# A change to a kernel

A Trainium2 kernel in Tile. Each change is traced through the code before it is run; then its result is given, and at the end why.

## The inputs

From the reference program:

~~~python
D_MODEL = 1024
BATCH = 1
SEQ = 512
DEPTH = 1
DEC_BATCH = 1
DEC_SEQ = 32
PAST_LEN = 128
CHUNK = 64
PLE_DIM = 256
M_HEADS = 4
M_INNER = 2 * D_MODEL
M_HD = M_INNER // M_HEADS
CONV_W = 4
H_EXPAND = 128
H_WIDTH = D_MODEL
H_HEADS = H_WIDTH // H_EXPAND
IN_SIZES = (M_INNER, M_INNER, M_INNER, M_HEADS, M_HEADS, H_WIDTH, H_WIDTH, H_WIDTH, H_WIDTH, D_MODEL, D_MODEL)
N_IN = 3 * M_INNER + 2 * M_HEADS + 4 * H_WIDTH + 2 * D_MODEL
EPS = 1e-6
kernel_name = 'mlstm_hgrn2_gated_stream_step'
_drawn_inputs = setup_inputs
def setup_inputs(seed: int = 0) -> dict:
    key = jax.random.key(seed)
    ks = jax.random.split(key, 32)
    nrm = lambda k, s, sc: jax.random.normal(k, s, jnp.float32) * sc
    return {
        'x_prompt': nrm(ks[0], (BATCH, SEQ, D_MODEL), 1.0),
        'x_sample': nrm(ks[1], (DEC_BATCH, DEC_SEQ, D_MODEL), 1.0),
        'state_conv': nrm(ks[2], (DEPTH, DEC_BATCH, CONV_W - 1, M_INNER), 1.0),
        'state_mlstm_C': nrm(ks[3], (DEPTH, DEC_BATCH, M_HEADS, M_HD, M_HD), 0.05),
        'state_mlstm_n': nrm(ks[4], (DEPTH, DEC_BATCH, M_HEADS, M_HD), 0.05),
        'state_mlstm_m': nrm(ks[5], (DEPTH, DEC_BATCH, M_HEADS), 1.0),
        'state_hgrn': nrm(ks[6], (DEPTH, DEC_BATCH, H_HEADS, H_EXPAND, H_EXPAND), 0.1),
        'p_prompt': nrm(ks[7], (DEPTH, BATCH, SEQ, PLE_DIM), 1.0),
        'p_sample': nrm(ks[8], (DEPTH, DEC_BATCH, DEC_SEQ, PLE_DIM), 1.0),
        'norm_g': 1.0 + nrm(ks[9], (DEPTH, D_MODEL), 0.1),
        'w_in': nrm(ks[10], (DEPTH, D_MODEL, N_IN), D_MODEL ** -0.5),
        'b_ig': nrm(ks[11], (DEPTH, M_HEADS), 0.1),
        'b_fg': jnp.linspace(3.0, 6.0, M_HEADS)[None, :] + nrm(ks[12], (DEPTH, M_HEADS), 0.1),
        'conv_w': nrm(ks[13], (DEPTH, CONV_W, M_INNER), CONV_W ** -0.5),
        'conv_b': nrm(ks[14], (DEPTH, M_INNER), 0.02),
        'w_qm': nrm(ks[15], (DEPTH, M_HEADS, M_HD, M_HD), M_HD ** -0.5),
        'w_km': nrm(ks[16], (DEPTH, M_HEADS, M_HD, M_HD), M_HD ** -0.5),
        'mnorm_g': 1.0 + nrm(ks[17], (DEPTH, M_INNER), 0.1),
        'm_skip': 1.0 + nrm(ks[18], (DEPTH, M_INNER), 0.1),
        'w_brm': nrm(ks[19], (DEPTH, M_INNER, D_MODEL), M_INNER ** -0.5),
        'hgrn_lb': nrm(ks[20], (DEPTH + 1, H_WIDTH), 0.1),
        'hnorm_g': 1.0 + nrm(ks[21], (DEPTH, H_WIDTH), 0.1),
        'w_brh': nrm(ks[22], (DEPTH, H_WIDTH, D_MODEL), H_WIDTH ** -0.5),
        'w_out': nrm(ks[23], (DEPTH, D_MODEL, D_MODEL), D_MODEL ** -0.5),
        'w_ple': nrm(ks[24], (DEPTH, PLE_DIM, D_MODEL), PLE_DIM ** -0.5),
        'w_pg': nrm(ks[25], (DEPTH, D_MODEL, D_MODEL), D_MODEL ** -0.5),
        'final_g': 1.0 + nrm(ks[26], (D_MODEL,), 0.1),
    }
def setup_inputs(seed=0):
    import zlib
    import numpy as np
    out = dict(_drawn_inputs(seed))
    spreads = {}
    factors = {'state_hgrn': 8.0, 'm_skip': 3.442}
    for name, (base, spread) in spreads.items():
        noise = np.random.default_rng([zlib.crc32(name.encode()), seed]).standard_normal(out[name].shape)
        drawn = base * np.exp(spread * noise) if base else spread * noise
        out[name] = __import__('jax').numpy.asarray(drawn.astype(out[name].dtype))
    for name, factor in factors.items():
        out[name] = (out[name] * factor).astype(out[name].dtype)
    return out
~~~

## The kernel

This version passes the check below. Parts that the changes do not touch are left out, as marked.

~~~python
from contextlib import ExitStack
import numpy as np
import concourse.bass as bass
import concourse.tile as tile
from concourse import mybir
from concourse._compat import with_exitstack
F32 = mybir.dt.float32
F32R = mybir.dt.float32r
I32 = mybir.dt.int32
U8 = mybir.dt.uint8
AF = mybir.ActivationFunctionType
ALU = mybir.AluOpType
P = 128
D = 1024
KD = D // P
NS = 32
NP = 512
T = NS + NP
TH = T // 2
MH = 4
HD = 512
KH = HD // P
HH = 8
NB = NP // P
VW = HD + 4
VH = VW // 2
EPS = 1e-6
NEG = -1e30
HB = NP // 2 + NS
LEVELS = (1, 2, 4, 8, 16, 32, 64)
GAP = 12
STEPS = (2, 3, 3, 3, 3, 3, 3)
SLOT = 550
NSLOT = 27
NEVAC = 17
NRAWBUF = 3
WQ = 256
BRCONV = 2
WARM = 8
U3AT = 1
GATED = 2
LASTBR = 2
WSPLIT = 256
TAIL = (5, 4)
V_FG, V_CW, V_CB, V_MG, V_SK, V_LB, V_HG, V_CS, V_GV = 0, 8, 72, 88, 104, 120, 136, 144, 192
NV = 195
@with_exitstack
def hybrid_step(ctx: ExitStack, tc: tile.TileContext, a, o):
    nc = tc.nc
    V, S, G, PE = nc.vector, nc.scalar, nc.gpsimd, nc.tensor
    cp = ctx.enter_context(tc.tile_pool(name="cp", bufs=1))
    wp = ctx.enter_context(tc.tile_pool(name="wp", bufs=3))
    sp = ctx.enter_context(tc.tile_pool(name="sp", bufs=NSLOT))
    tp = ctx.enter_context(tc.tile_pool(name="tp", bufs=2))
    pd = ctx.enter_context(tc.tile_pool(name="pd", bufs=2, space=bass.MemoryType.PSUM))
    pa = ctx.enter_context(tc.tile_pool(name="pa", bufs=2, space=bass.MemoryType.PSUM))
    dr = ctx.enter_context(tc.tile_pool(name="dr", bufs=1, space=bass.MemoryType.DRAM))
    def slot(name, dt=F32):
        return sp.tile([P, SLOT], dt, tag="s", name=name)
    def eslot(name, dt=F32):
        return sp.tile([P, SLOT], dt, tag="e", name=name, bufs=NEVAC)
    def small(name, shape, dt=F32, bufs=2, tag=None):
        return tp.tile(shape, dt, tag=tag or name, name=name, bufs=bufs)
    def two(ap):
        return ap.rearrange("p (a b) -> p a b", a=2)
    def pdense(name):
        return pd.tile([P, 2, 512], F32, tag="d", name=name)
    def paux(name):
        return pa.tile([P, 2, 512], F32, tag="a", name=name)
    def split(src, name):
        hi, lo = slot(name + "h", F32R), slot(name + "l", F32R)
        S.copy(hi[:, :T], src)
        V.tensor_tensor(lo[:, :T], src, hi[:, :T].bitcast(F32), ALU.subtract)
        return hi, lo
    def weight(src, name, cols=1024, eng=V):
        raw = wp.tile([P, 1024], F32, tag="wr", name=name + "r", bufs=NRAWBUF)
        nc.sync.dma_start(raw[:, :cols], src)
        hi = wp.tile([P, 1024], F32R, tag="wh", name=name + "h")
        lo = wp.tile([P, 1024], F32R, tag="wl", name=name + "l")
        for c in range(0, cols, WSPLIT):
            c = slice(c, min(c + WSPLIT, cols))
            S.copy(hi[:, c], raw[:, c])
            eng.tensor_tensor(lo[:, c], raw[:, c], hi[:, c].bitcast(F32), ALU.subtract)
        return hi, lo
    def dense(w, off, step, m, xs, name, cut=TH, ps=None):
        ps = pdense(name) if ps is None else ps
        n = len(xs)
        halves = (slice(0, cut), slice(cut, T))
        for k, (xh, xl) in enumerate(xs):
            for j, (ww, xx) in enumerate(((w[0], xh), (w[0], xl), (w[1], xh))):
                for b, c in enumerate(halves):
                    PE.matmul(
                        ps[:m, b, : c.stop - c.start],
                        ww[:, off + k * step : off + k * step + m],
                        xx[:, c],
                        start=(k == 0 and j == 0),
                        stop=(k == n - 1 and j == 2),
                    )
        return ps[:m, :, :TH] if cut == TH else ps
    def rsqrt(y, v, p, n, iters=3):
        t = small("rsq_t", [P, 8], I32)
        u = small("rsq_u", [P, 8])
        V.tensor_scalar(t[:p, :n], v.bitcast(I32), 1, None, ALU.logical_shift_right)
        V.tensor_scalar(y.bitcast(I32), t[:p, :n], -1, 0x5F3759DF, ALU.mult, ALU.add)
        for _ in range(iters):
            V.tensor_tensor(u[:p, :n], y, y, ALU.mult)
            V.scalar_tensor_tensor(u[:p, :n], u[:p, :n], -0.5, v, ALU.mult, ALU.mult)
            V.scalar_tensor_tensor(y, u[:p, :n], 1.5, y, ALU.add, ALU.mult)
    vec = cp.tile([P, NV], F32, name="vec")
    def pick(out, op, base, chan, step, keep, fill):
        G.memset(out, keep)
        G.affine_select(
            out=out, in_=out, compare_op=op, fill=fill, base=base, pattern=[[step, P]], channel_multiplier=chan
        )
    NF = 3
    xt, wf = [], []
    def load(k):
        t = eslot(f"x{k}")
        nc.sync.dma_start(t[:, : T + 1], a["xT"][k])
        xt.append(t)
        if k % 2 == 0:
            wf.append([wp.tile([P, 1024], F32, tag="wr", name=f"wf{k}r", bufs=NRAWBUF)])
        nc.sync.dma_start(wf[-1][0][:, k % 2 * NF * P : (k % 2 + 1) * NF * P], a["w_first"][k])
    for k in range(KD - 2):
        load(k)
        if k == 3:
            nc.sync.dma_start(vec, a["vec"])
    gv = vec[:MH, V_GV : V_GV + 3]
    ident = cp.tile([P, P], F32, name="ident")
    pick(ident, ALU.not_equal, 0, 1, -1, 0.0, 1.0)
    ones = cp.tile([P, 2], F32, name="ones")
    G.memset(ones, 1.0)
    zero4 = cp.tile([P, 4], F32, name="zero4")
    G.memset(zero4, 0.0)
    one4 = cp.tile([P, 4], F32, name="one4")
    G.memset(one4, 0.0)
    G.memset(one4[:, 0:1], 1.0)
    def vcol(i):
        return vec[:, i : i + 1]
    def rms_cols(acc, blocks, name, pc=None):
        pc = pc or paux(name + "pc")
        n = len(blocks)
        st = small("rms_s", [P, 8])
        V.memset(st[:, :n], 1.0)
        for i, (t0, m) in enumerate(blocks):
            PE.matmul(pc[:m, 0, 2 * i : 2 * i + 2], acc[:, t0 : t0 + m], ones, start=True, stop=True)
        i = 0
        while i < n:
            j = i
            while j < n and blocks[j][1] == blocks[i][1]:
                j += 1
            m = blocks[i][1]
            V.tensor_scalar(st[:m, i:j], pc[:m, 0, 2 * i : 2 * j : 2], 1.0 / D, EPS, ALU.mult, ALU.add)
            i = j
        r = small("rms_r", [P, 8])
        rsqrt(r[:, :n], st[:, :n], P, n)
        return r
    def bcast(out, r, i, m):
        PE.matmul(out, r[:m, i : i + 1].to_broadcast([m, P]), ident[:m, :m], start=True, stop=True)
    def conv_in(ft, acc, raw):
        ub = eslot(f"ub{ft}")
        G.tensor_copy(ub[:, 0:3], vec[:, V_CS + 3 * ft : V_CS + 3 * ft + 3])
        G.tensor_copy(ub[:, 35:38], zero4[:, 0:3])
        for d, s_, c in (
            (ub[:, 3:35], acc[:, 0, :NS], slice(0, NS)),
            (ub[:, 38 : 38 + TH - NS], acc[:, 0, NS:TH], slice(NS, TH)),
            (ub[:, 38 + TH - NS : 550], acc[:, 1, :], slice(TH, T)),
        ):
            if raw:
                V.tensor_tensor(d, s_, rb[:, c], ALU.mult)
            else:
                S.copy(d, s_)
        return ub
    def conv_scale(ub):
        for d, c in ((slice(3, 35), slice(0, NS)), (slice(38, 550), slice(NS, T))):
            V.tensor_tensor(ub[:, d], ub[:, d], rb[:, c], ALU.mult)
    sq = []
    x0 = []
    xs = []
    def steps(ps, w, ks, off=0, step=P, m=P):
        for k in ks:
            for j, (ww, xx) in enumerate(((w[0], x0[k][0]), (w[0], x0[k][1]), (w[1], x0[k][0]))):
                for b in range(2):
                    PE.matmul(
                        ps[:m, b, :TH],
                        ww[:, off + k * step : off + k * step + m],
                        xx[:, b * TH : (b + 1) * TH],
                        start=(k == 0 and j == 0),
                        stop=(k == KD - 1 and j == 2),
                    )
    uo = cp.tile([P, 16, 2, 3], F32, name="uo")
    ya = [cp.tile([P, T], F32, name=f"ya{f}") for f in range(KD)]
    st8 = [dict(ub=[], cc=[], cs=[], vt=[], z=[]) for _ in range(MH)]
    cmask = cp.tile([P, P], F32, name="cmask")
    pick(cmask, ALU.is_ge, 0, -1, 1, 0.0, NEG)
    anti = cp.tile([P, P], F32, name="anti")
    pick(anti, ALU.not_equal, 1 - P, 1, 1, 0.0, 1.0)
    cmask3 = cp.tile([3 * NS, NS], F32, name="cmask3")
    vone = cp.tile([3 * NS, 4], F32, name="vone")
    for i in range(3):
        G.tensor_copy(cmask3[i * NS : (i + 1) * NS], cmask[:NS, :NS])
        G.tensor_copy(vone[i * NS : (i + 1) * NS], (one4, zero4, one4)[i][:NS])
    tri = cp.tile([P, 2, P], F32, name="tri")
    pick(tri[:, 0, :], ALU.is_gt, 0, 1, -1, 1.0, 0.0)
    pick(tri[:, 1, :], ALU.is_gt, 0, -1, 1, 1.0, 0.0)
    sxt = cp.tile([P, P], F32, name="sxt")
    lmask = cp.tile([P, len(LEVELS), HB], U8, name="lmask")
    def stream(todo):
        w = weight(a["w_in"][todo[0][0]], f"wi{todo[0][0]}") if todo else None
        for i, (u, cut, then) in enumerate(todo):
            nxt = weight(a["w_in"][todo[i + 1][0]], f"wi{todo[i + 1][0]}") if i + 1 < len(todo) else None
            ps = pdense(f"d{u}")
            halves = (slice(0, cut), slice(cut, T))
            for k, (xh, xl) in enumerate(xs):
                for j, (ww, xx) in enumerate(((w[0], xh), (w[0], xl), (w[1], xh))):
                    for b, c in enumerate(halves):
                        PE.matmul(
                            ps[:, b, : c.stop - c.start],
                            ww[:, k * P : (k + 1) * P],
                            xx[:, c],
                            start=(k == 0 and j == 0),
                            stop=(k == KD - 1 and j == 2),
                        )
                if k == KD - 1:
                    then(ps[:, :, :TH] if cut == TH else ps)
                    w = nxt
                yield
    class Pump:
        def __init__(self, todo):
            self.rest, self.done = stream(todo), 0
        def to(self, n):
            while self.done < n:
                next(self.rest, None)
                self.done += 1
        def run(self, chain):
            for n in chain:
                self.to(self.done + n)
        def end(self):
            for _ in self.rest:
                pass
    def conv_first(ft, ub):
        G.tensor_copy(uo[:, ft, 0, :], ub[:, 547:550])
        G.tensor_copy(uo[:, ft, 1, :], ub[:, 32:35])
        cv = slot(f"cv{ft}")
        S.activation(cv[:, :547], ub[:, :547], AF.Identity, scale=vcol(V_CW + 4 * ft), bias=vcol(V_CB + ft))
        return cv
    def conv_rest(ft, ub, cv):
        for j in range(1, 4):
            V.scalar_tensor_tensor(
                cv[:, :547], ub[:, j : j + 547], vcol(V_CW + 4 * ft + j), cv[:, :547], ALU.mult, ALU.add
            )
    def conv_silu(ft, cv):
        c = slot(f"c{ft}")
        S.activation(c[:, :NS], cv[:, :NS], AF.Silu)
        S.activation(c[:, NS:T], cv[:, 35:547], AF.Silu)
        return c
    def conv(h):
        t = st8[h]
        ft = h * KH + len(t["cc"])
        ub = t["ub"][len(t["cc"])]
        cv = conv_first(ft, ub)
        conv_rest(ft, ub, cv)
        c = conv_silu(ft, cv)
        t["cc"].append(c)
        t["cs"].append(split(c[:, :T], f"cs{ft}"))
    def fill(h):
        def value(f, acc):
            t = eslot(f"vt{h}{f}")
            S.copy(two(t[:, :T]), acc)
            st8[h]["vt"].append(t)
        def gate(f, acc):
            z = eslot(f"z{h}{f}")
            act = S.activation(two(z[:, :T]), acc, AF.Silu)
            st8[h]["z"].append((z, act))
        def inner(f, acc):
            st8[h + 1]["ub"].append(conv_in((h + 1) * KH + f, acc, False))
            if 0 < f < BRCONV:
                conv(h + 1)
        todo = []
        if h:
            todo += [(16 + h * KH + f, TH, lambda acc, f=f: value(f, acc)) for f in range(KH)]
        todo += [(32 + h * KH + f, TH, lambda acc, f=f: gate(f, acc)) for f in range(KH)]
        if h + 1 < MH:
            todo += [((h + 1) * KH + f, TH, lambda acc, f=f: inner(f, acc)) for f in range(KH)]
        return todo
    def stage_gates(fg, ig):
        e, bl, *rr, m, em = (t[:MH] for t in ya)
        lf = wl = e
        nm = m
        ct = tp.tile([P, T + NS], F32, tag="bc", name="rst")
        rst = ct[:MH, :T]
        ct = tp.tile([P, T + NS], F32, tag="bc", name="d0")
        d0 = ct[:MH, :T]
        S.activation(fg, fg, AF.Identity, bias=gv[:, 1:2])
        yield
        V.scalar_tensor_tensor(e, fg, -1.0, fg, ALU.mult, ALU.min)
        S.activation(e, e, AF.Exp)
        S.activation(e, e, AF.Ln, bias=1.0)
        yield
        V.scalar_tensor_tensor(lf, fg, 0.0, e, ALU.min, ALU.subtract)
        G.memset(rst, 1.0)
        G.memset(rst[:, 0:1], 0.0)
        G.memset(rst[:, NS:T:P], 0.0)
        V.tensor_tensor_scan(bl, rst, lf, 0.0, ALU.mult, ALU.add)
        V.scalar_tensor_tensor(rr[0], ig, gv[:, 0:1], bl, ALU.add, ALU.subtract)
        G.memset(d0, 0.0)
        ble = lambda b: bl[:, NS + b * P + P - 1 : NS + b * P + P]
        for b in range(1, NB):
            V.tensor_copy(d0[:, NS + b * P : NS + b * P + 1], ble(b - 1))
        V.tensor_tensor_scan(m[:, :NS], d0[:, :NS], rr[0][:, :NS], gv[:, 2:3], ALU.add, ALU.max)
        V.tensor_tensor_scan(m[:, NS:], d0[:, NS:], rr[0][:, NS:], 0.0, ALU.add, ALU.max)
        V.tensor_tensor(em, bl, m, ALU.add)
        mo = small("mo", [MH, 2])
        V.tensor_copy(mo[:, 0:1], em[:, T - 1 : T])
        V.tensor_copy(mo[:, 1:2], em[:, NS - 1 : NS])
        for i in range(1, NB):
            for b in range(NB - i):
                c = slice(NS + b * P, NS + (b + 1) * P)
                V.tensor_scalar(rr[i][:, c], rr[i - 1][:, c], ble(b + i - 1), None, ALU.add)
        wir = small("wir", [MH, NS], bufs=1)
        V.tensor_scalar(nm, m, -1.0, None, ALU.mult)
        yield
        S.activation(em, em, AF.Exp, scale=-1.0)
        S.activation(wir, nm[:, :NS], AF.Exp, bias=gv[:, 2:3])
        for b in range(NB):
            c = slice(NS + b * P, NS + (b + 1) * P)
            S.activation(wl[:, c], rr[NB - 1 - b][:, c], AF.Exp, bias=nm[:, T - 1 : T])
        S.activation(wl[:, :NS], rr[0][:, :NS], AF.Exp, bias=nm[:, NS - 1 : NS])
        nm_d = dr.tile([MH, T + NS], F32, name="nm_d")
        nc.scalar.dma_start(nm_d[:, :T], nm)
        nc.scalar.dma_start(nm_d[:, T:], wir)
        nc.scalar.dma_start(o["m"], mo)
        r3s = []
        r3t = small("r3", [MH, 3, 3 * NS], bufs=1, tag="kws")
        for i, r in enumerate((rr[0], wl, em)):
            r3 = r3t[:, i]
            G.tensor_copy(
                r3.rearrange("p (o t) -> p o t", o=3), r[:, :NS].rearrange("p (o t) -> p o t", o=1).to_broadcast([MH, 3, NS])
            )
            r3s.append(r3)
        yield nm_d, rr, wl, em, r3s
    def stage_cols(rr, wl, em, r3s):
        pc = paux("cols")
        srcs = [(rr[i], b) for i in range(NB) for b in range(NB - i)] + [(wl, b) for b in range(NB)] + [(em, b) for b in range(NB)]
        for i, (r, b) in enumerate(srcs):
            PE.transpose(pc[:, 0, 4 * i : 4 * i + 4], r[:, NS + b * P : NS + (b + 1) * P], ident[:MH, :MH])
        for i, r in enumerate(r3s):
            PE.transpose(pc[: 3 * NS, 1, 4 * i : 4 * i + 4], r, ident[:MH, :MH])
        col = cp.tile([P, 18, MH], F32, name="col")
        V.tensor_copy(col.rearrange("p a b -> p (a b)"), pc[:, 0, :72])
        cols = cp.tile([3 * NS, 3, MH], F32, name="cols")
        V.tensor_copy(cols.rearrange("p a b -> p (a b)"), pc[: 3 * NS, 1, :12])
        combo = {}
        for i in range(NB):
            for b in range(NB - i):
                combo[(b, b + i)] = len(combo)
        return col, cols, combo
    def stage_decay(h):
        bc = tp.tile([P, T + NS], F32, tag="bc", name=f"bc{h}")
        nc.scalar.dma_start(bc, nm_d[h : h + 1, :].to_broadcast([P, T + NS]))
        d01 = [slot(f"dm{h}0"), slot(f"dm{h}1")]
        d2 = slot(f"dm{h}2")
        dj = [d01[0][:, 0:512], d01[1][:, 0:384], d2[:, 0:256], d2[:, 256:384]]
        ds = d2[: 3 * NS, 384 : 384 + NS]
        for j in range(NB):
            V.tensor_tensor(dj[j][:, :P], bc[:, NS + j * P : NS + (j + 1) * P], cmask, ALU.add)
        V.tensor_tensor(ds, bc[: 3 * NS, :NS], cmask3, ALU.add)
        for j in range(NB):
            for i in range(j, NB):
                d = dj[j][:, (i - j) * P : (i - j + 1) * P]
                src = d if i == j else bc[:, NS + i * P : NS + (i + 1) * P]
                S.activation(d, src, AF.Exp, bias=col[:, combo[(j, i)], h : h + 1])
        S.activation(ds, ds, AF.Exp, bias=cols[:, 0, h : h + 1])
        wi = cp.tile([P, NS], F32, name=f"wi{h}")
        G.tensor_copy(wi, bc[:, T : T + NS])
        st8[h].update(dj=dj, ds=ds, wi=wi)
    def triple(src, name):
        t = small(name, [P, KH, 3, NS], bufs=1)
        for f in range(KH):
            G.tensor_copy(t[:, f], src[f][:, :NS].rearrange("p (o t) -> p o t", o=1).to_broadcast([P, 3, NS]))
        return t.rearrange("p f o t -> p f (o t)")
    def stage_k(h):
        cs = st8[h]["cs"]
        kf, ks = [], []
        for u in range(2):
            w = weight(a["w_km"][h, u], f"wk{h}{u}", eng=V if h else G)
            for f in range(2):
                acc = dense(w, f * P, 256, P, cs, f"k{h}{u}{f}")
                t = eslot(f"kf{h}{u}{f}")
                read = S.mul(two(t[:, :T]), acc, HD**-0.5)
                if u == 0:
                    first = read
                kf.append(t)
                kh, kl = slot(f"kh{h}{u}{f}", F32R), slot(f"kl{h}{u}{f}", F32R)
                V.tensor_copy(kh[:, :NP], t[:, NS:T])
                V.tensor_tensor(kl[:, :NP], t[:, NS:T], kh[:, :NP].bitcast(F32), ALU.subtract)
                ks.append((kh, kl))
        ksm = triple(kf, "ksm")
        st8[h].update(kf=kf, ks=ks, ksm=ksm)
        return first
    def stage_q(h, u):
        t = st8[h]
        if u == 0:
            t.update(qs=[], qf=small("qf", [P, KH * NS]), qw=small("qw", [P, KH, 2, NS], F32R))
        w = weight(a["w_qm"][h, u], f"wq{h}{u}")
        for f in range(2):
            acc = dense(w, f * P, 256, P, t["cs"], f"q{h}{u}{f}")
            i = u * 2 + f
            qh, ql = eslot(f"qh{h}{i}", F32R), eslot(f"ql{h}{i}", F32R)
            read = S.copy(two(qh[:, :T]), acc)
            V.tensor_tensor(two(ql[:, :T]), acc, two(qh[:, :T].bitcast(F32)), ALU.subtract)
            S.copy(t["qf"][:, i * NS : (i + 1) * NS], acc[:, 0, :NS])
            t["qs"].append((qh, ql))
        if u:
            with tc.issue_after(read.ins):
                S.activation(small("silu", [1, 2]), ident[:1, :2], AF.Silu)
    def stage_scores(h):
        dj, ds, wi, ks, ksm, qs, qf, qw = (st8[h][k] for k in ("dj", "ds", "wi", "ks", "ksm", "qs", "qf", "qw"))
        for i in range(KH):
            qt = small("qt", [P, NS])
            G.tensor_tensor(qt, qf[:, i * NS : (i + 1) * NS], wi, ALU.mult)
            G.tensor_copy(qw[:, i, 0], qt)
            G.tensor_tensor(qw[:, i, 1], qt, qw[:, i, 0].bitcast(F32), ALU.subtract)
        sh2, sl2 = slot(f"sh2{h}", F32R), slot(f"sl2{h}", F32R)
        st = []
        for j in range(NB):
            pn = paux(f"sc{h}{j}")
            n = NP - j * P
            for f in range(KH):
                for i, (x, y) in enumerate(((0, 0), (0, 1), (1, 0))):
                    PE.matmul(
                        pn[:, 0, :n],
                        ks[f][x][:, j * P : (j + 1) * P],
                        qs[f][y][:, NS + j * P : T],
                        start=(f == 0 and i == 0),
                        stop=(f == KH - 1 and i == 2),
                    )
            V.tensor_tensor(dj[j], pn[:, 0, :n], dj[j], ALU.mult)
            if j < 2:
                sh, sl = slot(f"sh{h}{j}", F32R)[:, :n], slot(f"sl{h}{j}", F32R)[:, :n]
            else:
                sh, sl = (x[:, (j - 2) * 256 : (j - 2) * 256 + n] for x in (sh2, sl2))
            S.copy(sh, dj[j])
            V.tensor_tensor(sl, dj[j], sh.bitcast(F32), ALU.subtract)
            st.append((sh, sl))
        pn = paux(f"scs{h}")
        for f in range(KH):
            PE.matmul(
                pn[: 3 * NS, 0, :NS],
                ksm[:, f],
                qf[:, f * NS : (f + 1) * NS],
                start=(f == 0),
                stop=(f == KH - 1),
            )
        dss = small("dss", [3 * NS, NS], F32R)
        V.tensor_tensor(ds, pn[: 3 * NS, 0, :NS], ds, ALU.mult)
        V.tensor_copy(dss, ds)
        V.tensor_tensor(dss[2 * NS :], ds[2 * NS :], dss[2 * NS :].bitcast(F32), ALU.subtract)
        st8[h].update(st=st, dss=dss)
    def memory(h, f, kw, vv, pool=paux):
        pn = pool(f"C{h}{f}")
        for b in range(NB):
            for j, (x, y) in enumerate(((0, 0), (0, 1), (1, 0))):
                for g in range(2):
                    PE.matmul(
                        pn[:, g, :VH],
                        kw[b][x][:, f * P : (f + 1) * P],
                        vv[b][y][:, g * VH : (g + 1) * VH],
                        start=(b == 0 and j == 0),
                        stop=(b == NB - 1 and j == 2),
                    )
            if b < NB - 1:
                yield
        co = eslot(f"Co{h}{f}")
        S.copy(two(co[:, :VW]), pn[:, :, :VH])
        nc.sync.dma_start(o["Cp"][h, f], co[:, :VW])
        yield
    kv_d = dr.tile([2 * NB, 2, P, VW], F32, name="kv_d")
    def mchain(h, pump):
        t = st8[h]
        nv = 8 * KH if h else 0
        kf, ksm = t["kf"], t["ksm"]
        kw = []
        for b in range(NB):
            yield 4 if h else 1
            pt = paux(f"kt{h}{b}")
            for f in range(KH):
                PE.transpose(pt[:, 0, f * P : (f + 1) * P], kf[f][:, NS + b * P : NS + (b + 1) * P], ident)
            kh, kl = slot(f"kwh{h}{b}", F32R), slot(f"kwl{h}{b}", F32R)
            wc = col[:, 10 + b, h : h + 1]
            S.mul(kh[:, :HD], pt[:, 0, :], wc)
            V.scalar_tensor_tensor(kl[:, :HD], pt[:, 0, :], wc, kh[:, :HD].bitcast(F32), ALU.mult, ALU.subtract)
            kw.append((kh, kl))
        yield 4 if h else 1
        pt = paux(f"kts{h}")
        for f in range(KH):
            PE.transpose(pt[: 3 * NS, 0, f * P : (f + 1) * P], ksm[:, f], ident)
        kws = small("kws", [3 * NS, HD], F32R, bufs=1)
        wc = cols[:, 1, h : h + 1]
        S.mul(kws, pt[: 3 * NS, 0, :], wc)
        lo = slice(2 * NS, 3 * NS)
        V.scalar_tensor_tensor(kws[lo], pt[lo, 0, :], wc[lo], kws[lo].bitcast(F32), ALU.mult, ALU.subtract)
        c0 = kf
        for f in range(KH):
            nc.sync.dma_start(c0[f][:, :VW], a["C0"][h, f])
        yield max(0, nv - pump.done)
        vt = t["vt"]
        vv = []
        for b in range(NB):
            yield 1
            pt = paux(f"vt{h}{b}")
            for f in range(KH):
                PE.transpose(pt[:, 0, f * P : (f + 1) * P], vt[f][:, NS + b * P : NS + (b + 1) * P], ident)
            vh, vl = slot(f"vh{h}{b}", F32R), slot(f"vl{h}{b}", F32R)
            S.copy(vh[:, :HD], pt[:, 0, :])
            V.tensor_tensor(vl[:, :HD], pt[:, 0, :], vh[:, :HD].bitcast(F32), ALU.subtract)
            G.tensor_copy(vh[:, HD:VW], one4)
            G.tensor_copy(vl[:, HD:VW], zero4)
            vv.append((vh, vl))
        yield 1
        pt = paux(f"vts{h}")
        vsm = triple(vt, "vsm")
        for f in range(KH):
            PE.transpose(pt[: 3 * NS, 0, f * P : (f + 1) * P], vsm[:, f], ident)
        vs = small("vs", [3 * NS, VW], F32R, bufs=1)
        S.copy(vs[:, :HD], pt[: 3 * NS, 0, :])
        G.tensor_copy(vs[:, HD:VW], vone)
        lo = slice(NS, 2 * NS)
        V.tensor_tensor(vs[lo, :HD], pt[lo, 0, :], vs[lo, :HD].bitcast(F32), ALU.subtract)
        yield 4
        if h == MH - 1:
            for b in range(NB):
                for i in range(2):
                    nc.sync.dma_start(kv_d[b, i, :, :HD], kw[b][i][:, :HD].bitcast(F32))
                    nc.sync.dma_start(kv_d[NB + b, i, :, :VW], vv[b][i][:, :VW].bitcast(F32))
        else:
            for f in range(KH):
                for _ in memory(h, f, kw, vv):
                    pass
        st, dss, qw, wi = (t[k] for k in ("st", "dss", "qw", "wi"))
        yb = []
        c0s = []
        for f in range(KH):
            ch, cl = eslot(f"c0h{h}{f}", F32R), eslot(f"c0l{h}{f}", F32R)
            S.copy(ch[:, :VW], c0[f][:, :VW])
            V.tensor_tensor(cl[:, :VW], c0[f][:, :VW], ch[:, :VW].bitcast(F32), ALU.subtract)
            c0s.append((ch, cl))
        stt = small("stat", [P, NB + 1, 2])
        den = small("den", [P, NB + 1])
        emc = small("emc", [P, NB + 1])
        V.memset(stt[:, NB, :], 1.0)
        V.memset(den[:, NB : NB + 1], 1.0)
        V.memset(emc[:, NB : NB + 1], 1.0)
        V.tensor_copy(emc[:, :NB], col[:, 14:18, h])
        V.tensor_copy(emc[:NS, NB : NB + 1], cols[:NS, 2, h : h + 1])
        for i in range(NB + 1):
            pn = paux(f"nm{h}{i}")
            if i < NB:
                p = P
                for j in range(i + 1):
                    for q, (x, y) in enumerate(((0, 0), (0, 1), (1, 0))):
                        for g in range(2):
                            PE.matmul(
                                pn[:, g, :VH],
                                st[j][x][:, (i - j) * P : (i - j + 1) * P],
                                vv[j][y][:, g * VH : (g + 1) * VH],
                                start=(j == 0 and q == 0),
                                stop=(j == i and q == 2),
                            )
            else:
                p = NS
                for g in range(2):
                    v = slice(g * VH, (g + 1) * VH)
                    for f in range(KH):
                        last = f == KH - 1
                        if last:
                            PE.matmul(pn[:NS, g, :VH], dss, vs[:, v], start=False, stop=False)
                        for x, m in ((1, 1), (0, 2)) if last else ((0, 2), (1, 1)):
                            PE.matmul(
                                pn[: m * NS, g, :VH],
                                qw[:, f, :m].rearrange("p o t -> p (o t)"),
                                c0s[f][x][:, v],
                                start=(f == 0 and x == 0),
                                stop=(last and x == 0),
                            )
            y = slot(f"y{h}{i}")
            S.copy(two(y[:p, :VW]), pn[:p, :, :VH])
            if i == NB:
                yl = slot(f"yl{h}")
                S.copy(two(yl[:p, :VW]), pn[NS : 2 * NS, :, :VH])
                V.tensor_tensor(y[:p, :VW], y[:p, :VW], yl[:p, :VW], ALU.add)
            bs = small("bs", [P, 6])
            V.bn_stats(bs[:p], y[:p, :HD])
            V.bn_aggr(stt[:p, i, :], bs[:p])
            V.tensor_copy(den[:p, i : i + 1], y[:p, HD : HD + 1])
            yb.append(y)
        n5 = NB + 1
        V.scalar_tensor_tensor(den, den, -1.0, den, ALU.mult, ALU.max)
        V.tensor_tensor(den, den, emc, ALU.max)
        V.reciprocal(den, den)
        vr, rs = small("vr", [P, n5]), small("rs", [P, n5])
        V.tensor_tensor(vr, stt[:, :, 1], den, ALU.mult)
        V.tensor_tensor(vr, vr, den, ALU.mult)
        V.tensor_scalar(vr, vr, EPS, None, ALU.add)
        rsqrt(rs, vr, P, n5)
        V.tensor_tensor(rs, rs, den, ALU.mult)
        for i in range(n5):
            p = P if i < NB else NS
            V.tensor_scalar(yb[i][:p, :HD], yb[i][:p, :HD], stt[:p, i, 0:1], rs[:p, i : i + 1], ALU.subtract, ALU.mult)
        for f in range(KH):
            yield 1
            pn = paux(f"Cs{h}{f}")
            for g in range(2):
                PE.matmul(
                    pn[:, g, :VH],
                    kws[:, f * P : (f + 1) * P],
                    vs[:, g * VH : (g + 1) * VH],
                    start=True,
                    stop=True,
                )
            V.scalar_tensor_tensor(
                two(c0[f][:, :VW]), two(c0[f][:, :VW]), wi[:, NS - 1 : NS], pn[:, :, :VH], ALU.mult, ALU.add
            )
            nc.sync.dma_start(o["Cs"][h, f], c0[f][:, :VW])
        hs = []
        for f in range(KH):
            yield max(GAP if f == 0 else 1, nv + 8 * (f + 1) - pump.done)
            ft = h * KH + f
            pt = paux(f"yt{ft}")
            for b in range(NB):
                PE.transpose(pt[:, 0, b * P : (b + 1) * P], yb[b][:, f * P : (f + 1) * P], ident)
            PE.transpose(pt[:, 1, :NS], yb[NB][:NS, f * P : (f + 1) * P], ident[:NS, :NS])
            c, (z, act) = t["cc"][f], t["z"][f]
            with tc.issue_after(act.ins):
                S.mul(c[:, :T], c[:, :T], vcol(V_SK + ft))
            g = vcol(V_MG + ft)
            V.scalar_tensor_tensor(c[:, NS:T], pt[:, 0, :], g, c[:, NS:T], ALU.mult, ALU.add)
            V.scalar_tensor_tensor(c[:, :NS], pt[:, 1, :NS], g, c[:, :NS], ALU.mult, ALU.add)
            V.tensor_tensor(c[:, :T], c[:, :T], z[:, :T], ALU.mult)
            hs.append(split(c[:, :T], f"hm{ft}"))
        t["hs"] = hs
    def stage_br(h):
        hs = st8[h]["hs"]
        for u in range(4):
            w = weight(a["w_brm"][h, u], f"wbm{h}{u}")
            for f in range(2):
                acc = dense(w, f * P, 256, P, hs, f"ya{h}{u}{f}")
                y = ya[u * 2 + f]
                if h == 0:
                    S.copy(two(y), acc)
                else:
                    V.tensor_tensor(two(y), acc, two(y), ALU.add)
            if h + 1 < MH and len(st8[h + 1]["cc"]) < KH:
                conv(h + 1)
        st8[h].clear()
    def level_masks():
        V.tensor_copy(sxt[:, 0:1], ya[KD - 1][:, 0:1])
        nc.sync.dma_start(sxt, a["sxt"])
        for i, c in enumerate(LEVELS):
            V.tensor_scalar(
                lmask[:, i, : 2 * P].rearrange("p (b t) -> p b t", b=2),
                sxt.rearrange("p (o t) -> p o t", o=1).to_broadcast([P, 2, P]),
                float(c),
                None,
                ALU.is_ge,
            )
            V.tensor_scalar(lmask[:, i, 2 * P :], sxt[:, :NS], float(c), None, ALU.is_ge)
    with tc.manual_schedule(engines={mybir.EngineType.Activation, mybir.EngineType.DVE, mybir.EngineType.PE}):
        warm = small("warm", [P, P], bufs=1, tag="vsm")
        V.memset(warm, 0.0)
        wps = paux("warm")
        for _ in range(WARM):
            PE.matmul(wps[:, 0, :P], warm, warm, start=True, stop=True)
        acc = [pdense("u0"), pdense("u1")]
        pc = paux("r0pc")
        acc.append(paux("u2"))
        def products(k):
            for f in range(NF):
                steps(acc[f], wf[k // 2][1:], (k,), (k % 2 * NF + f) * P, 0)
        for k in range(KD):
            t = xt[k]
            hi, lo = slot(f"x0h{k}", F32R), slot(f"x0l{k}", F32R)
            g = t[:, T : T + 1]
            S.mul(hi[:, :T], t[:, :T], g)
# ... lines 685 to 687 left out
            if k % 2 == 0:
                w += [wp.tile([P, 1024], F32R, tag="w" + n, name=f"wf{k}{n}") for n in "hl"]
# ... lines 690 to 692 left out
            if k == 1:
                load(KD - 2)
                load(KD - 1)
            sqk = eslot(f"r0q{k}")[:, :T]
            if k in (1, 3, 5, 6, 7):
                S.activation(sqk, t[:, :T], AF.Square)
# ... lines 699 to 719 left out
        steps(acc[3], w3, range(U3AT, KD))
        rb = slot("rb")
        S.copy(rb[:, NS:T], pb[:, 0, :])
        S.copy(rb[:, :NS], pb[:, 1, :NS])
        conv_scale(uin[0])
        def norm(k):
            t = xt[k]
            V.scalar_tensor_tensor(t[:, :T], t[:, :T], t[:, T : T + 1], rb[:, :T], ALU.mult, ALU.mult)
            xh = cp.tile([P, T], F32R, name=f"xh{k}")
            xl = cp.tile([P, T], F32R, name=f"xl{k}")
            S.copy(xh, t[:, :T])
            xs.append((xh, xl))
        def norm_low(k):
            (V if k % 2 else G).tensor_tensor(xs[k][1], xt[k][:, :T], xs[k][0].bitcast(F32), ALU.subtract)
# ... lines 734 to 748 left out
        wv.append(weight(a["w_in"][17], "wv1", eng=G))
        fg = eslot("fg")[:MH, :T]
        ig = eslot("ig")[:MH, :T]
        V.tensor_tensor(two(fg), gp[0:4, :, :TH], two(rb[:MH, :T]), ALU.mult)
        V.tensor_tensor(two(ig), gp[32:36, :, :TH], two(rb[:MH, :T]), ALU.mult)
# ... lines 754 to 756 left out
        def values():
            f = len(pv)
            pv.append(dense(wv[f], 0, P, P, xs if f else x0, f"v{f}"))
            if f + 2 < KH:
                wv.append(weight(a["w_in"][18 + f], f"wv{f + 2}", eng=G))
        def values_out():
            t = eslot(f"vt{len(vt)}")
            if vt:
                S.copy(two(t[:, :T]), pv[len(vt)])
            else:
                V.tensor_tensor(two(t[:, :T]), pv[0], two(rb[:, :T]), ALU.mult)
            vt.append(t)
        def silu():
            f = len(cc)
            cc.append(conv_silu(f, cv[f]))
            hi, lo = slot(f"cs{f}h", F32R), slot(f"cs{f}l", F32R)
            S.copy(hi[:, :T], cc[f][:, :T])
            cs.append((hi, lo))
        def silu_low(f):
            hi, lo = cs[f]
            V.tensor_tensor(lo[:, :T], cc[f][:, :T], hi[:, :T].bitcast(F32), ALU.subtract)
# ... lines 778 to 795 left out
    with tc.manual_schedule(engines={mybir.EngineType.PE}):
        for h in range(MH):
# ... lines 798 to 803 left out
            if h == 0:
                with tc.issue_after(read.ins):
                    *_, (nm_d, *rows) = gates
                    lb, lc = cp.tile([P, HH], F32, name="lb"), cp.tile([P, HH], F32, name="lc")
# ... lines 808 to 832 left out
    NA = NP // 2
    def unrev(t):
        return t[:, HB - 1 :: -1]
    def view(t, off, dims):
        base = t[:, 0:T]
        return bass.AP(base.tensor, base.offset + off, [list(base.ap[0])] + [list(d) for d in dims])
# ... lines 839 to 842 left out
    def units():
        def forget(h, acc):
            lbc, lcc = lb[:, h : h + 1], lc[:, h : h + 1]
            tf, kk = eslot(f"tf{h}"), eslot(f"hk{h}")
            S.activation(unrev(tf), acc[:, 0, :HB], AF.Sigmoid)
            S.activation(tf[:, HB:T], acc[:, 1, :NA], AF.Sigmoid)
            S.activation(unrev(kk), acc[:, 0, :HB], AF.Sigmoid, scale=-1.0)
            S.activation(kk[:, HB:T], acc[:, 1, :NA], AF.Sigmoid, scale=-1.0)
            V.tensor_scalar(tf[:, :T], tf[:, :T], lcc, lbc, ALU.mult, ALU.add)
            V.tensor_scalar(kk[:, :T], kk[:, :T], lcc, None, ALU.mult)
            hs[h].update(tf=tf, kk=kk)
        def query(h, acc):
            tf, kk = hs[h]["tf"], hs[h]["kk"]
            q0, qq, kq = eslot(f"q0{h}"), slot(f"hq{h}"), slot(f"kq{h}")
            S.activation(unrev(q0), acc[:, 0, :HB], AF.Sigmoid)
            S.activation(q0[:, HB:T], acc[:, 1, :NA], AF.Sigmoid)
            V.tensor_tensor(unrev(q0), acc[:, 0, :HB], unrev(q0), ALU.mult)
            V.tensor_tensor(q0[:, HB:T], acc[:, 1, :NA], q0[:, HB:T], ALU.mult)
            V.tensor_tensor(qq[:, :T], q0[:, :T], tf[:, :T], ALU.mult)
            G.tensor_tensor(kq[:, :T], q0[:, :T], kk[:, :T], ALU.mult)
            hs[h].update(q0=q0, qq=qq, kq=kq)
        def value(h, acc):
            ii = eslot(f"hi{h}")
            S.copy(unrev(ii), acc[:, 0, :HB])
            S.copy(ii[:, HB:T], acc[:, 1, :NA])
            hs[h]["ii"] = ii
        def gate(h, acc):
            gg = eslot(f"hg{h}")
            S.activation(two(gg[:, :T]), acc, AF.Sigmoid)
            V.tensor_tensor(two(gg[:, :T]), acc, two(gg[:, :T]), ALU.mult)
            hs[h]["gg"] = gg
        def merge_a(f, acc):
            t = eslot(f"ga{f}")
            S.activation(two(t[:, :T]), acc, AF.Sigmoid)
            V.tensor_tensor(ya[f], ya[f], t[:, :T], ALU.mult)
        def merge_b(f, acc):
            t = eslot(f"gb{f}")
            S.activation(two(t[:, :T]), acc, AF.Sigmoid)
            gbs.append(t)
# ... lines 882 to 889 left out
    def chain(h):
        tf, kk, q0, qq, kq, ii = (hs[h][k] for k in ("tf", "kk", "q0", "qq", "kq", "ii"))
        at = tp.tile([P, HB], F32, tag="bc", name=f"at{h}")
# ... lines 893 to 897 left out
        for li, c in enumerate(LEVELS):
            smp = c < NS
            n = HB if smp else NA
            km = tp.tile([P, NA], F32, tag="vs", name=f"km{h}{c}", bufs=1)
# ... lines 902 to 951 left out
        aa = tp.tile([P, 2, 2, P], F32, tag="kws", name=f"aa{h}", bufs=1)
# ... lines 953 to 962 left out
        kts, its = kit[:, 0], kit[:, 1]
# ... lines 964 to 1009 left out
        hv, hr = small("hv", [P, 5]), small("hr", [P, 5])
# ... lines 1011 to 1025 left out
    def finish(h):
        ov, osb, gg = (hs[h][k] for k in ("ov", "osb", "gg"))
        pt = paux(f"hoT{h}")
        for b, (_, _, j) in enumerate(chunks):
            PE.transpose(pt[:, 0, b * P : (b + 1) * P], ov[:, b * P : (b + 1) * P], ident if j else anti)
        PE.transpose(pt[:, 1, :NS], osb, anti[:NS, P - NS :])
        g = vcol(V_HG + h)
        ob = slot(f"ob{h}")
        V.scalar_tensor_tensor(ob[:, NS:T], pt[:, 0, :], g, gg[:, NS:T], ALU.mult, ALU.mult)
        V.scalar_tensor_tensor(ob[:, :NS], pt[:, 1, :NS], g, gg[:, :NS], ALU.mult, ALU.mult)
        obf.append(ob)
        hs[h].clear()
# ... lines 1038 to 1049 left out
    for k in range(2):
        t = slot(f"p{k}")
        nc.sync.dma_start(t[:, :T], a["pT"][k])
        ps_.append(split(t[:, :T], f"ps{k}"))
    def ple_units(n):
        for f in range(len(ple), len(ple) + n):
            w = weight(a["w_ple"][f], f"wple{f}", cols=2 * P)
            acc = dense(w, 0, P, P, ps_, f"ple{f}")
            t = eslot(f"pleo{f}")
            S.copy(two(t[:, :T]), acc)
            ple.append(t)
# ... lines 1061 to 1085 left out
    def pg_unit(b, f):
# ... lines 1087 to 1089 left out
        for k, (xh, xl) in enumerate(h1s):
            for j, (ww, xx) in enumerate(((w[0], xh), (w[0], xl), (w[1], xh))):
                PE.matmul(
                    ps, ww[:, k * P : (k + 1) * P], xx[:, c], start=(k == 0 and j == 0), stop=(k == KD - 1 and j == 2)
                )
        t = eslot(f"pg{b}{f}")
        S.activation(t[:, :TH], ps, AF.Sigmoid)
        V.tensor_tensor(t[:, :TH], t[:, :TH], ple[f][:, c], ALU.mult)
        V.tensor_tensor(h1[f][:, c], h1[f][:, c], t[:, :TH], ALU.add)
        q = slot(f"r1q{b}{f}")[:, :TH]
        S.activation(q, h1[f][:, c], AF.Square)
        if f:
            V.tensor_tensor(q, q, squares[b], ALU.add)
        squares[b] = q
    def norm_bcast(b, r):
        pb = paux(f"r1pb{b}")
        for i, (t0, m) in enumerate(blocks):
            bcast(pb[:, 0, t0 : t0 + m], r, i, m)
        return pb
    def norm_out(b, pb):
        c = slice(b * TH, (b + 1) * TH)
        for f in range(KD):
            t = h1[f][:, c]
            V.scalar_tensor_tensor(t, t, vcol(V_FG + f), pb[:, 0, :TH], ALU.mult, ALU.mult)
            nc.sync.dma_start(o["y"][f, :, c], t)
    def memories():
        for f in range(KH):
            yield from memory(MH - 1, f, kw, vv, pdense)
# ... lines 1118 to 1140 left out
def _units(w, cols):
    k, f = w.shape
    return np.ascontiguousarray(
        w.reshape(k // P, P, f // cols, cols).transpose(2, 1, 0, 3).reshape(f // cols, P, k // P * cols)
    )
def _chan(v):
    return v.reshape(-1, P).T
def kernel(**inputs):
# ... lines 1149 to 1199 left out
    ins = {k: nc.dram_tensor("in_" + k, v.shape, mybir.dt.from_np(v.dtype), kind="ExternalInput").ap() for k, v in arrays.items()}
    res = {k: nc.dram_tensor("out_" + k, s, F32, kind="ExternalOutput").ap() for k, s in outs.items()}
# ... lines 1202 to 1219 left out
~~~

## The check

Each version is built for the chip and then run in the instruction-level simulator with its race detector on. The run must end, and the outputs must be finite and agree with the reference within bounds. A version can fail by a data race, a semaphore race, a deadlock, NaN or inf, wrong values, a read of memory that it has not written, or a refusal by the build. The simulator fills memory that was never written with NaN and refuses most reads of bytes that still belong to an earlier tile. Tile gives a tile its slot at its first write; tiles of one tag take their slots in the order in which the code first writes them, while other ready work may be reordered; a deadlock over slots is found when the kernel is built.

## Change 1, to the kernel above

~~~diff
--- before.py
+++ after.py
@@ -31,8 +31,8 @@
 GAP = 12
 STEPS = (2, 3, 3, 3, 3, 3, 3)
 SLOT = 550
-NSLOT = 27
-NEVAC = 17
+NSLOT = 26
+NEVAC = 18
 NRAWBUF = 3
 WQ = 256
 BRCONV = 2
@@ -471,7 +471,7 @@
                     )
             if b < NB - 1:
                 yield
-        co = eslot(f"Co{h}{f}")
+        co = slot(f"Co{h}{f}")
         S.copy(two(co[:, :VW]), pn[:, :, :VH])
         nc.sync.dma_start(o["Cp"][h, f], co[:, :VW])
         yield
~~~

### Trace

1. Hunks in order.
 - `NSLOT = 27` to `26`: the tag "s" of `sp` loses one slot of `[P, 550]` fp32.
 - `NEVAC = 17` to `18`: the tag "e" of the same pool gains one slot of the same size.
 - In `memory`, `co = eslot(...)` becomes `co = slot(...)`: the `Co{h}{f}` tile moves from "e" to "s". Its writer `S.copy(two(co[:, :VW]), ...)` and its reader, the DMA to `o["Cp"][h, f]`, keep their form.

2. Space and legality. Before, 27 + 17 = 44 slots; after, 26 + 18 = 44, each 550 × 4 = 2200 bytes per partition. The total does not move. `slot` defaults to F32 as `eslot` does, and VW = 516 fits in 550, so the ScalarE copy out of PSUM and the DMA out of SBUF have the same operand kinds as before.

3. Does tag "e" suffer? It holds one slot more and serves fewer tiles, since only `Co` left. Nothing there is tightened.

4. Does tag "s" suffer? Take h = 0 at `for f in range(KH): for _ in memory(h, f, kw, vv)`, and list the "s" tiles already written whose accesses come later in the code.
 - `cc`: `conv_silu` takes `slot(f"c{ft}")`, four tiles. They are read by `S.mul(c[:, :T], ...)` at the end of `mchain`. All four exist, because `stage_k` contracts over `cs`, which is made from them. Held: 4.
 - `st`: `slot(f"sh{h}{j}")` and `sl` for j = 0, 1 give 4, and `sh2`, `sl2` give 2. The `nm` matmuls read them later. Held: 6.
 - `kw`: `kwh`, `kwl` for b = 0..3 give 8. Each `memory` call reads all four pairs, in columns `f * P`, so the last reader is the f = 3 call. Held: 8.
 - `vv`: `vh`, `vl` for b = 0..3 give 8, read by `memory` and then by `nm`. Held: 8.
 The sum is 26.

5. Might `stage_scores` come after `memory`, so that the 6 are not held yet? Its call is in the left-out lines. However, `st, dss, qw, wi = (t[k] ...)` follows the `memory` loop with no `yield` between, and `memory` is drained in place there. The scores code has therefore been issued before it. The slots of `dj`, `ks` and `cs` may be free by then; they are not in the sum.

6. First trip, f = 0. `pn = paux("C00")` fills over 4 × 3 × 2 matmuls. `S.copy(two(co...), pn...)` is the first write of `Co00`, which asks for a 27th slot where `NSLOT` is 26. With 27 slots it would just have fitted; before the change it drew on "e" anyway.

7. Can one of the 26 be released while the copy is held?
 - `kw` needs the matmuls of f = 1, 2, 3. PE is in `tc.manual_schedule(engines={...PE})`, so it keeps code order. f = 1 can use the second `pa` buffer (`bufs=2`). f = 2 needs the buffer of `C00`, which is released only by the held `S.copy`. The f = 3 reader of `kw` is never reached.
 - `vv` and `st` have their last readers in the `nm` matmuls, later on PE than f = 2.
 - `cc` needs the `yt` transposes and the multiply by `z`, later still, and those depend on `y` tiles.
 None is released.

8. Could reordering help, with `Co00` written before some of the 26? Tiles of one tag are first written in code order, and all 26 stand before `Co00`. Could ScalarE pass it with `y` copies? `y{h}{i}` is also tag "s", later in order, and needs the `nm` matmuls. No freedom is left.

9. Does the pump add or remove holders? For h = 0 the yields up to `memory` total 4 + 1 + 0 + 4 + 1 + 4 = 14 steps, under two units of 8. `conv(h + 1)` from `inner` sits at f = 1, the sixth unit, so it adds none here. It could only raise the count.

10. The last head goes another way: at h = MH - 1 = 3 the tiles go to `kv_d` and `memories()` runs later with `pdense`. Its surroundings are partly left out, but h = 0 is reached first.

11. Weighing. No unordered access, unwritten read or altered value appears; the data path of `Co` is the same. The one fault is in the count: 26 held tiles, a 27th request, and a cycle of `Co00` copy → slot → `kw` release → f = 3 matmuls → `pa` buffer of `C00` → `Co00` copy. It holds on every schedule that keeps PE in code order. The forecast is a deadlock over slots, found when the kernel is built.

Verdict before the run: it deadlocks (chance of passing: 4 in 100).

### Result

The version deadlocked.

~~~text
DeadlockException: Deadlock detected!
Tile stat_5699 (needed by I-5702, InstMemset from kernel.py::551) is waiting for a slot of tag 'stat' (without tag= or offset=, a tile's tag is its name) of pool 'tp' (bufs=2); all of that tag's slots are held by stat_1799, stat_3735.
Tile den_5700 (needed by I-5703, InstMemset from kernel.py::552) is waiting for a slot of tag 'den' (without tag= or offset=, a tile's tag is its name) of pool 'tp' (bufs=2); all of that tag's slots are held by den_1800, den_3736.
Tile emc_5701 (needed by I-5704, InstMemset from kernel.py::553) is waiting for a slot of tag 'emc' (without tag= or offset=, a tile's tag is its name) of pool 'tp' (bufs=2); all of that tag's slots are held by emc_1801, emc_3737.
Tile hv_9743 (needed by I-9745, InstMemset from kernel.py::1011) is waiting for a slot of tag 'hv' (without tag= or offset=, a tile's tag is its name) of pool 'tp' (bufs=2); all of that tag's slots are held by hv_8819, hv_9284.
Tile bc3_6664 (needed by I-6665, InstDMACopy from kernel.py::360) is waiting for a slot of tag 'bc' of pool 'tp' (bufs=2); all of that tag's slots are held by bc1_2736, bc2_4700.
Tile vs_3564 (needed by I-3566, InstTensorCopy from kernel.py::527) is waiting for a slot of tag 'vs' (without tag= or offset=, a tile's tag is its name) of pool 'tp' (bufs=1); all of that tag's slots are held by vs_1641.
Tile Co00_1696 (needed by I-1697, InstTensorCopy from kernel.py::475) is waiting for a slot of tag 's' of pool 'sp' (bufs=26); all of that tag's slots are held by c0_718, c1_794, c2_855, c3_865, kwh00_1475, kwh01_1490, kwh02_1505, kwh03_1520, kwl00_1476, kwl01_1491, kwl02_1506, kwl03_1521, sh00_1401, sh01_1419, sh20_1385, sl00_1402, sl01_1420, sl20_1386, vh00_1555, vh01_1585, vh02_1602, vh03_1619, vl00_1556, vl01_1586, vl02_1603, vl03_1620.
[cut]
~~~

## Why change 1 failed

Another version passed the same check. Against the failing version:

~~~diff
--- before.py
+++ after.py
@@ -31,10 +31,9 @@
 GAP = 12
 STEPS = (2, 3, 3, 3, 3, 3, 3)
 SLOT = 550
-NSLOT = 26
-NEVAC = 18
+NSLOT = 27
+NEVAC = 17
 NRAWBUF = 3
-WQ = 256
 BRCONV = 2
 WARM = 8
 U3AT = 1
@@ -471,7 +470,7 @@
                     )
             if b < NB - 1:
                 yield
-        co = slot(f"Co{h}{f}")
+        co = eslot(f"Co{h}{f}")
         S.copy(two(co[:, :VW]), pn[:, :, :VH])
         nc.sync.dma_start(o["Cp"][h, f], co[:, :VW])
         yield
~~~

The message gives `Co00_1696` waiting for tag 's' with `bufs=26`, all 26 held: `c0` to `c3` (4), `kwh00` to `kwh03` and `kwl00` to `kwl03` (8), `sh00`, `sh01`, `sh20` and their `sl` partners (6), `vh00` to `vh03` and `vl00` to `vl03` (8).

The cause is `co = slot(f"Co{h}{f}")` together with `NSLOT = 26`. The first write of `Co00` is `S.copy(two(co[:, :VW]), pn[:, :, :VH])`. Every `memory` call reads all of `kw` and `vv`; `st` and `vv` are read again by the `nm` matmuls, and `c` by `S.mul(c[:, :T], ...)`. PE is manually scheduled, and `pa` has two buffers, so the f = 2 matmuls likely wait for the PSUM tile that the held copy must empty. The waits on `stat`, `den`, `emc`, `vs`, `bc` and `hv` are likely consequences.

The deciding rule, from the message and the stated behaviour of Tile: a tile needs a free slot of its tag at its first write, and slots of one tag go in code order.

The passing version takes `co` from "e" again and sets 27 and 17. It also drops `WQ = 256`, which no printed line reads. The move takes `Co` out of "s", which cures the cycle. Whether 27 slots with `co` still in "s", or 26 with `co` in "e", would build is not run.

On a chip. The build stops while the instructions are being ordered, so no program exists and nothing reaches a chip.

The trace in hindsight. The forecast was right. Step 4 decided it: its 4 + 6 + 8 + 8 = 26 matches the holders in the message name for name, and steps 6 and 7 tie the held copy to the later PE work. Step 5 inferred the place of the `stage_scores` call, which is in left-out lines; the `sh` and `sl` holders confirm it. Step 9 reasoned about the pump for h = 0, whose driver is also left out; no tile of head 1 stands among the holders of 's', which agrees. Step 6's remark that 27 "would just have fitted" is not run as a build. The result settles the doubt of step 8: no reordering freed a slot. No second fault was named.

To carry over. When a tile moves to another tag, or a tag loses a slot, count the tiles of that tag already written whose last readers come after the moved tile's first write, and check whether those readers wait on that write, here through a two-buffer PSUM tag on an engine kept in code order.
